# A change to a kernel

A Trainium2 kernel in raw Bass for eight cores. Each change is traced through the code before it is run; then its result is given, and at the end why.

## The inputs

From the reference program:

~~~python
D_MODEL = 4096
BATCH = 4
SEQ = 2048
DEPTH = 1
ATTN_WIDTH = D_MODEL // 2
CONV_WIDTH = D_MODEL - ATTN_WIDTH
MIX_WIDTH = ATTN_WIDTH + CONV_WIDTH
HEAD_DIM = 128
V_HEAD_DIM = 2 * HEAD_DIM
N_DIFF_HEADS = ATTN_WIDTH // V_HEAD_DIM
CONV_GROUP = 128
N_CONV_GROUPS = CONV_WIDTH // CONV_GROUP
CONV_TAPS = 31
ROPE_THETA = 500000.0
ROPE_DIM = HEAD_DIM // 4
D_FF = -(-8 * D_MODEL // (3 * 256)) * 256
Q_BLOCK = 128
Q_COLS = N_DIFF_HEADS * 2 * HEAD_DIM
K_COLS = N_DIFF_HEADS * 2 * HEAD_DIM
V_COLS = N_DIFF_HEADS * V_HEAD_DIM
GLU_COLS = 2 * CONV_WIDTH
N_IN = Q_COLS + K_COLS + V_COLS + GLU_COLS
DEEPNORM_ALPHA = (2 * DEPTH) ** 0.25
DEEPNORM_BETA = (8 * DEPTH) ** -0.25
LN_EPS = 1e-5
MAX_POS_OFFSET = 1024
kernel_name = 'hybrid_diffattn_conformer_deepnorm'
def setup_inputs(seed: int = 0) -> dict:
    key = jax.random.key(seed)
    ks = jax.random.split(key, 24)
    f32 = jnp.float32
    L, D, F = DEPTH, D_MODEL, D_FF
    def nrm(k, shape, scale):
        return jax.random.normal(k, shape, f32) * scale
    x = nrm(ks[0], (BATCH, SEQ, D), 1.0)
    offset = jax.random.randint(ks[1], (BATCH, 1), 0, MAX_POS_OFFSET, dtype=jnp.int32)
    positions = offset + jnp.arange(SEQ, dtype=jnp.int32)[None, :]
    w_in = nrm(ks[2], (L, D, N_IN), D ** -0.5)
    b_glu = nrm(ks[3], (L, GLU_COLS), 0.02)
    conv_w = nrm(ks[4], (L, CONV_TAPS, CONV_WIDTH), CONV_TAPS ** -0.5)
    conv_b = nrm(ks[5], (L, CONV_WIDTH), 0.02)
    conv_ln_g = 1.0 + nrm(ks[6], (L, CONV_WIDTH), 0.02)
    conv_ln_b = nrm(ks[7], (L, CONV_WIDTH), 0.02)
    lam_q1 = nrm(ks[8], (L, HEAD_DIM), 0.1)
    lam_k1 = nrm(ks[9], (L, HEAD_DIM), 0.1)
    lam_q2 = nrm(ks[10], (L, HEAD_DIM), 0.1)
    lam_k2 = nrm(ks[11], (L, HEAD_DIM), 0.1)
    subln_g = 1.0 + nrm(ks[12], (L, V_HEAD_DIM), 0.02)
    w_o = nrm(ks[13], (L, MIX_WIDTH, D), MIX_WIDTH ** -0.5 * DEEPNORM_BETA)
    ln1_g = 1.0 + nrm(ks[14], (L, D), 0.02)
    ln1_b = nrm(ks[15], (L, D), 0.02)
    w_gate = nrm(ks[16], (L, D, F), D ** -0.5)
    w_up = nrm(ks[17], (L, D, F), D ** -0.5)
    w_down = nrm(ks[18], (L, F, D), F ** -0.5 * DEEPNORM_BETA)
    ln2_g = 1.0 + nrm(ks[19], (L, D), 0.02)
    ln2_b = nrm(ks[20], (L, D), 0.02)
    return {'x': x, 'positions': positions, 'w_in': w_in, 'b_glu': b_glu,
            'conv_w': conv_w, 'conv_b': conv_b, 'conv_ln_g': conv_ln_g, 'conv_ln_b': conv_ln_b,
            'lam_q1': lam_q1, 'lam_k1': lam_k1, 'lam_q2': lam_q2, 'lam_k2': lam_k2,
            'subln_g': subln_g, 'w_o': w_o, 'ln1_g': ln1_g, 'ln1_b': ln1_b,
            'w_gate': w_gate, 'w_up': w_up, 'w_down': w_down, 'ln2_g': ln2_g, 'ln2_b': ln2_b}
~~~

## The kernel

This version passes the check below. Parts that the changes do not touch are left out, as marked.

~~~python
import itertools
import math
import numpy as np
import concourse.bass as bass
import concourse.mybir as mybir
from concourse.bass_utils import run_bass_kernel_spmd
F32 = mybir.dt.float32
BF16 = mybir.dt.bfloat16
I32 = mybir.dt.int32
AF = mybir.ActivationFunctionType
ALU = mybir.AluOpType
AX = mybir.AxisListType
D = 4096
S = 2048
B = 4
TA = 1088
TB = S - TA
# ... lines 18 to 20 left out
KS = 4
KL = 14
NS = (NFB - KL) // KS
NP1 = 8
ALPHA = 2.0 ** 0.25
# ... lines 26 to 30 left out
W_K = 16
# ... lines 32 to 56 left out
class Buf:
    __slots__ = ("name", "writer", "readers", "sem", "cnt", "tw", "tr", "we")
    def __init__(self, name):
        self.name = name
        self.writer = None
        self.readers = []
# ... lines 63 to 67 left out
class SemPool:
# ... lines 69 to 74 left out
    def get(self):
        if self.i == len(self.sems):
            self.sems.append(self.nc.alloc_semaphore(name=f"s{self.i}"))
# ... lines 78 to 81 left out
class Prog:
# ... lines 83 to 89 left out
        self.waited = {e: {} for e in self.eng}
# ... lines 91 to 95 left out
    def buf(self, name, dma=False):
        b = Buf(f"{name}#{self.nid}")
        self.nid += 1
        if dma:
            b.sem = self.sempool.get()
            self.dmabufs.append(b)
        return b
    def _waits(self, eng, toks):
# ... lines 104 to 108 left out
        for t in toks:
            if t is None:
                continue
            key, sem, val, src = t
# ... lines 113 to 118 left out
        for key, (sem, val) in best.items():
            w[key] = val
            out.append((sem, val))
# ... lines 122 to 136 left out
    def ready(self, reads, writes, eng="pe"):
# ... lines 138 to 143 left out
    def _time(self, eng, reads, writes, cost):
        t0 = max(self.clock[eng], self.ready(reads, writes, eng))
# ... lines 146 to 153 left out
    def op(self, eng, fn, reads=(), writes=(), cost=0.2):
        toks = self._deps(reads, writes)
        waits = self._waits(eng, toks)
        self.ecnt[eng] += 1
        tok = ("e_" + eng, self.esem[eng], self.ecnt[eng], eng)
        self.q[eng].append((waits, [fn], (self.esem[eng], 1)))
        self._time(eng, reads, writes, cost)
        self._update(tok, reads, writes)
    def snapshot(self):
        toks = []
        for e in COMPUTE:
            if self.ecnt[e]:
                toks.append(("e_" + e, self.esem[e], self.ecnt[e], "bar"))
        for b in self.dmabufs:
            if b.cnt:
                toks.append(("d_" + b.name, b.sem, b.cnt, "bar"))
        return toks
    def dma(self, queue, fns, reads, writes, owner, nbytes=0, extra=()):
        toks = self._deps(reads, writes) + list(extra)
        waits = self._waits(queue, toks)
        owner.cnt += 16 * len(fns)
        tok = ("d_" + owner.name, owner.sem, owner.cnt, "dma")
        self.q[queue].append((waits, list(fns), (owner.sem, 16)))
        t0 = max(self.clock[queue], self.ready(reads, writes, queue))
        self.clock[queue] = t0 + 0.1 * len(fns)
        if queue == "pool":
            d = max(self.dq.get(queue, 0.0), t0) + nbytes / 315e3
            t1 = d + 2.0
        else:
            d = max(self.dq.get(queue, 0.0), t0) + nbytes / 200e3
            t1 = d + 3.0
        self.dq[queue] = d
        for b in reads:
            b.tr = max(b.tr, t1)
        for b in writes:
            b.tw = t1
            b.tr = 0.0
            b.we = "dma"
        self._update(tok, reads, writes)
# ... lines 193 to 196 left out
    def fence(self, targets, toks=None):
        toks = self.snapshot() if toks is None else toks
        for e in targets:
            self.pending[e] = self.pending[e] + list(toks)
# ... lines 201 to 211 left out
def dvc(n):
    return (150.0 + 1.042 * n) * 1e-3
def acc_(n):
    return (190.0 + 0.834 * n) * 1e-3
class Mem:
# ... lines 217 to 219 left out
        self.cur = base
        self.top = top
    def at(self, name, shape, dt, off):
        n = int(np.prod(shape[1:])) * (2 if dt == BF16 else 4)
        assert off + n <= self.top, (self.tag, name, off, n, self.top)
        return self.nc.alloc_sbuf_tensor_at(self.tag + name, list(shape), dt, offset=off), (off + n + 31) // 32 * 32
    def new(self, name, shape, dt):
        t, self.cur = self.at(name, shape, dt, self.cur)
        return t
def build_variant(nc, P, env, kind):
    tag = "ab"[kind]
    T = TB if kind else TA
    XN = XB0 if kind else TA
    XO = TA - XB0 if kind else 0
    Q0 = TA if kind else 0
    KEYS = S if kind else TA
    G = T // 2
    NCH = 1 if G <= 512 else 2
    CW = G // NCH
    wst, xto, xtp, posb, cst, tmp, yt = (env[k] for k in ("wst", "xto", "xtp", "posb", "cst", "tmp", "yt"))
    kts, qts, vsd, cvd, mts, hsd, rsd, PS = (env[k] for k in ("kts", "qts", "vsd", "cvd", "mts", "hsd", "rsd", "PS"))
    M = Mem(nc, tag, (nc.sbuf_base + 63) // 64 * 64, nc.sbuf_top)
# ... lines 242 to 253 left out
    KR = [CSTb, SETb]
    SLOT0 = M.cur
    SL = [M.at(f"sl{i}", [128, 4096], BF16, SLOT0 + 8192 * i)[0] for i in range(8)]
    SLh = [[P.buf(f"sl{i}{h}", dma=True) for h in range(2)] for i in range(8)]
    XOFF = SLOT0 + 8 * 8192
    XSZ = max(32 * XN * 2, 32 * G * 4)
    ROFF = XOFF + XSZ
    assert XOFF + 32 * T * 4 <= nc.sbuf_top and 32 * T * 4 <= XSZ + 64 * G * 2 + 8192
    XT, xe = M.at("xt", [128, 32, XN], BF16, XOFF)
    XTg = [P.buf(f"xt{k}", dma=True) for k in range(8)]
    BK = [PS[:, 512 * i:512 * (i + 1)] for i in range(8)]
    BKb = [P.buf(f"bk{i}") for i in range(8)]
    class Ring:
# ... lines 267 to 271 left out
        def next(self):
            r = self.ids[self.i % len(self.ids)]
            self.i += 1
            return r
    ringsl = Ring(range(4))
    ringgl = Ring(range(4, 8))
    def slot_half(s, half, widx, src_half=None):
# ... lines 279 to 282 left out
    def load_slot(widx, ring=ringsl):
        s = ring.next()
        for half in range(2):
# ... lines 286 to 293 left out
    NVST = 4
    VST = [m1.new(f"vst{i}", [128, 256], BF16) for i in range(NVST)]
    VSTb = [P.buf(f"vst{i}", dma=True) for i in range(NVST)]
    if kind:
        COSP = m1.new("cosp", [128, 1024], F32)
        SINP = m1.new("sinp", [128, 1024], F32)
        COSPb = P.buf("cossinp")
        p2_start = m1.cur
    COS = m1.new("cos", [128, XN], F32)
    SIN = m1.new("sin", [128, XN], F32)
    COSb = P.buf("cossin")
    if not kind:
        p2_start = m1.cur
# ... lines 307 to 329 left out
    up = [SLh[i][h] for i in range(4) for h in range(2)]
    def sop(eng, fn, reads=(), writes=(), cost=1.2):
        P.op(eng, fn, reads=[CSTb, TMPb, SCRb] + list(reads), writes=[SCRb, SETb] + up + list(writes), cost=cost)
# ... lines 333 to 381 left out
    class Job:
# ... lines 383 to 388 left out
        def part(self, k0, k1):
# ... lines 390 to 399 left out
            rd = [XTg[g] for g in range(k0 // 4, (k1 + 3) // 4)]
# ... lines 401 to 440 left out
    def rope(b1, b2, x0, n, CO, SI, cb, dst, dlist, d0, scale):
        y1, y2 = stgi[0] % NSTG, (stgi[0] + 1) % NSTG
        stgi[0] += 2
        p1, p2 = BK[b1][:, 0:n], BK[b2][:, 0:n]
# ... lines 445 to 458 left out
    def qk(wbase, o, dram, dlist, chunks, CO, SI, cb, scale, ring, first=None, part=None):
        dst = dram[o]
# ... lines 461 to 485 left out
    def vpanel(h, tiles, ring, kmaj=False):
# ... lines 487 to 553 left out
    for half in range(2):
# ... lines 555 to 557 left out
        for _ in range(4):
# ... lines 559 to 568 left out
        if sum(2 for _ in js) >= 8:
            break
    for _ in kmajor([j for q in js for j in q[2:]]):
# ... lines 572 to 576 left out
        for _ in glu(g, gs[g], pre_done[g]):
            pump()
    ringp1 = Ring(range(4, 8))
# ... lines 580 to 599 left out
        for _ in ogen:
# ... lines 601 to 607 left out
        for _ in glu(g):
            pump()
    ringp1.ids = [0, 1, 5, 6, 7] if kind else [0, 1]
# ... lines 611 to 636 left out
    gview = lambda ap: ap.rearrange("p (c w) -> p c w", c=NCH)
    glslots = [SLh[i][h] for i in range(4, 8) for h in range(2)]
    def conv_ln():
        SB = [[2, 3], [6, 7]] if NCH == 2 else [[2], [4]]
        QB = [4, 5] if NCH == 2 else [3]
        def load(gi, g):
            P.dma("sp", [lambda e: e.dma_start(out=CV[:, g, :], in_=cvd[g, :, gi * G:(gi + 1) * G])], reads=[CVD[g]],
                  writes=[CVb[g]] + (glslots if gi == 0 else []), owner=CVb[g], nbytes=256 * G)
        def stats(gi, g):
            x = g % 2
            sb = SB[gi]
            yield ("until", P.ready([CVb[g]], [SQb[x]], "act"))
            P.op("act", lambda e: e.activation(out=SQ[x][:, :], in_=CV[:, g, :], func=AF.Square), reads=[CVb[g]], writes=[SQb[x]], cost=acc_(G))
            def fn(e):
                for c in range(NCH):
                    e.matmul(BK[sb[c]][:, 0:CW], lhsT=ONESC[:, :], rhs=CV[:, g, c * CW:(c + 1) * CW], start=(g == 0), stop=(g == 15))
                for c in range(NCH):
                    ins = e.matmul(BK[QB[c]][:, 0:CW], lhsT=ONESC[:, :], rhs=SQ[x][:, c * CW:(c + 1) * CW], start=(g == 0), stop=(g == 15))
                return ins
            rd, wr = [CVb[g], SQb[x]] + KR, [BKb[b] for b in sb + QB]
            yield rd, wr, lambda: P.op("pe", fn, reads=rd, writes=wr, cost=2 * mmc(G))
        def var(gi):
            sb = SB[gi]
            for c in range(NCH):
                cs = slice(c * CW, (c + 1) * CW)
                P.op("act", lambda e, c=c, cs=cs: e.activation(out=VAR[:, cs], in_=BK[sb[c]][:, 0:CW], func=AF.Square), reads=[BKb[sb[c]]], writes=[VARb], cost=acc_(CW))
                P.op("dve", lambda e, c=c, cs=cs: e.tensor_tensor(out=VAR[:, cs], in0=BK[QB[c]][:, 0:CW], in1=VAR[:, cs], op=ALU.subtract),
                     reads=[BKb[QB[c]], VARb], writes=[VARb], cost=dvc(CW))
            P.op("act", lambda e: e.activation(out=VAR[:, :], in_=VAR[:, :], func=AF.Sqrt, bias=EPSC[:, 0:1], scale=1.0), reads=[VARb] + KR, writes=[VARb], cost=acc_(G) + 1.4)
            P.op("dve", lambda e: e.reciprocal(out=VAR[:, :], in_=VAR[:, :]), reads=[VARb], writes=[VARb], cost=6.5e-3 * G)
        def norm(gi, g):
            x = g % 2
            sb = SB[gi]
            mean = PS[:, 512 * sb[0]:512 * (sb[-1] + 1)].rearrange("p (c w) -> p c w", c=NCH)[:, :, 0:CW]
            P.op("dve", lambda e: e.tensor_tensor(out=gview(YT[x][:, :]), in0=gview(CV[:, g, :]), in1=mean, op=ALU.subtract),
                 reads=[CVb[g]] + [BKb[b] for b in sb], writes=[YTb[x]], cost=dvc(G))
            P.op("dve", lambda e: e.tensor_tensor(out=YT[x][:, :], in0=YT[x][:, :], in1=VAR[:, :], op=ALU.mult),
                 reads=[YTb[x], VARb], writes=[YTb[x]], cost=dvc(G))
            P.op("act", lambda e: e.activation(out=MS[x][:, :], in_=YT[x][:, :], func=AF.Silu,
                                               scale=CST[:, C_CLNG + g:C_CLNG + g + 1], bias=CST[:, C_CLNB + g:C_CLNB + g + 1]),
                 reads=[YTb[x]] + KR, writes=[MSb[x]], cost=acc_(G) + 0.2)
            P.dma("sp", [lambda e: e.dma_start(out=mts[16 + g, :, gi * G:(gi + 1) * G], in_=MS[x][:, :])], reads=[MSb[x]], writes=[MTC[gi][g]], owner=MSb[x], nbytes=256 * G)
        ahead = 3
        for g in range(16 + ahead):
            if g < 16:
                while not conv_end[g]:
                    yield ("conv",)
                yield ("until", conv_end[g])
                load(0, g)
            if g >= ahead:
                yield from stats(0, g - ahead)
        yield None
        var(0)
        for g in range(16 + ahead):
            if g < 16:
                yield None
                norm(0, g)
                load(1, g)
            if g >= ahead:
                yield from stats(1, g - ahead)
        yield None
        var(1)
# ... lines 699 to 704 stand in the diff
        qe = min((q // 128 + 1) * 128, Q0 + T)
        qtiles.append((q, qe - q))
# ... lines 707 to 719 stand in the diff
    p3 = Mem(nc, tag + "p3", SLOT0 + 4 * 8192, SLOT0 + 8 * 8192)
    ER = [[p3.new(f"er{i}{m}", [128, 512], F32) for m in range(2)] for i in range(NEP)]
    PR_ = [p3.new(f"pr{i}", [128, 512], BF16) for i in range(NP_)]
# ... lines 723 to 728 stand in the diff
    PTb = [P.buf("pt") for _ in range(2)]
    SMn = ("nmx", "sum", "w", "lam", "f", "ss", "rs", "rr")
    SMb = [{n: P.buf(n) for n in SMn} for _ in range(4)]
    MTA = [P.buf(f"mta{h}") for h in range(8)]
    eri, pri, pti = [0], [0], [0]
    SPAIR = [2, 4]
    BT, BO = 6, 7
    loaded = set()
    held = [None, None]
    att_fence = [None]
    def head_load(h):
        if h in loaded or h > 7:
            return
        loaded.add(h)
# ... lines 743 to 745 left out
        def gather(dst, dram, n):
            fns = []
            for m in range(2):
                c = 2 * h + m
                o, j = c // 8, c % 8
                for r0, r1, s0 in ((0, 16, 16 * j), (16, 32, 128 + 16 * j), (32, 128, 256 + 96 * j)):
                    fns.append(lambda e, m=m, o=o, r0=r0, r1=r1, s0=s0: e.dma_start(out=dst[r0:r1, m, 0:n], in_=dram[o, s0:s0 + r1 - r0, 0:n]))
            return fns
        o = h // 4
        P.dma("sp", gather(QTH[x], qts, T), reads=QD[o], writes=[QTHb[x]], owner=QTHb[x], nbytes=512 * T, extra=ex)
        P.dma("sp", gather(KTH[x], kts, KEYS), reads=KD[o], writes=[KTHb[x]], owner=KTHb[x], nbytes=512 * KEYS, extra=ex)
        nf = KEYS // 128
        fns = [lambda e, i=i: e.dma_start(out=VH[x][:, i:i + 8, :], in_=vsd[h, 128 * i:128 * (i + 8), :].rearrange("(t p) c -> p t c", p=128))
               for i in range(0, nf, 8)]
        if KEYS % 128:
            fns.append(lambda e: e.dma_start(out=VH[x][0:KEYS % 128, nf, :], in_=vsd[h, 128 * nf:KEYS, :]))
        P.dma("sp", fns, reads=VD[h], writes=[VHb[x]], owner=VHb[x], nbytes=512 * KEYS, extra=ex)
    class Step:
        def __init__(self, h, i, idx):
            self.h, self.x = h, h % 2
            self.qs, self.nq = qtiles[i]
            self.q0 = self.qs - Q0
# ... lines 768 to 777 left out
        def qk(self, ci, p):
# ... lines 779 to 781 left out
            rd, wr = [QTHb[x], KTHb[x]] + KR, [BKb[bk], BKb[bk + 1]]
            def emit():
                diag = c0 <= self.dk0 < c0 + w
                for m in range(2):
                    def fn(e, m=m):
                        ins = e.matmul(BK[bk + m][0:nq, 0:w], lhsT=QTH[x][:, m, self.q0:self.q0 + nq], rhs=KTH[x][:, m, c0:c0 + w],
                                       start=True, stop=not diag)
                        if diag:
                            dw = self.kend - self.dk0
                            off = self.qs - self.dk0
                            ins = e.matmul(BK[bk + m][0:nq, self.dk0 - c0:self.kend - c0], lhsT=IDENT[:, off:off + nq], rhs=MASK[:, 0:dw],
                                           start=False, stop=True)
                        return ins
                    P.op("pe", fn, reads=rd, writes=[BKb[bk + m]], cost=mmc(w) + (0.08 if diag else 0))
# ... lines 796 to 814 left out
        def factors(self):
# ... lines 816 to 818 left out
            mm = sm[0:nq, 32:34]
# ... lines 820 to 851 left out
        def tr(self, ci):
# ... lines 853 to 856 left out
            rd, wr = [PRb[pr]] + KR, [BKb[BT]]
            def emit():
                def fn(e):
                    for j in range(nj):
                        kw = min(128, w - 128 * j)
                        ins = e.matmul(BK[BT][0:kw, j * 128:j * 128 + nq], lhsT=PR_[pr][0:nq, j * 128:j * 128 + kw], rhs=IDENT[0:nq, 0:nq],
                                       start=True, stop=True)
                    return ins
                P.op("pe", fn, reads=rd, writes=wr, cost=nj * 0.081)
            return rd, wr, emit
        def trout(self, ci):
# ... lines 868 to 874 left out
            src = BK[BT][0:kw, 0:nj * 128].rearrange("p (j q) -> p j q", j=nj)[:, :, 0:nq]
            P.op("act", lambda e: e.activation(out=PT[pt][0:kw, 0:nj, 0:nq], in_=src, func=AF.Copy),
                 reads=[BKb[BT]], writes=[PTb[pt]], cost=acc_(nj * nq))
        def pv(self, ci):
            x, nq = self.x, self.nq
            c0, w = self.chunks[ci]
            assert held[x] == self.h
# ... lines 882 to 884 left out
            rd, wr = [PTb[pt], VHb[x]], [BKb[BO]]
            def emit():
                def fn(e):
                    for j in range(nj):
                        kw = min(128, w - 128 * j)
                        ins = e.matmul(BK[BO][0:nq, 0:256], lhsT=PT[pt][0:kw, j, 0:nq], rhs=VH[x][0:kw, c0 // 128 + j, :],
                                       start=(ci == 0 and j == 0), stop=(lastc and j == nj - 1))
                    return ins
                P.op("pe", fn, reads=rd, writes=wr, cost=nj * mmc(256))
            return rd, wr, emit
        def post_a(self):
            nq, sm, sb, y = self.nq, self.sm, self.sb, self.y
            P.op("act", lambda e: e.activation(out=OC[y][0:nq, :], in_=BK[BO][0:nq, 0:256], func=AF.Copy),
                 reads=[BKb[BO]], writes=[OCb[y]], cost=acc_(256))
        def post_b(self):
            nq, sm, sb, y = self.nq, self.sm, self.sb, self.y
            P.op("act", lambda e: e.activation(out=ON[y][0:nq, :], in_=OC[y][0:nq, :], func=AF.Square, accum_out=sm[0:nq, 36:37]),
                 reads=[OCb[y]], writes=[ONb[y], sb["ss"]], cost=acc_(256) + 0.2)
# ... lines 903 to 908 left out
        def post_d(self):
            nq, sm, sb, y = self.nq, self.sm, self.sb, self.y
            P.op("dve", lambda e: e.scalar_tensor_tensor(out=ON[y][0:nq, :], in0=OC[y][0:nq, :], scalar=sm[0:nq, 38:39], in1=G8[0:nq, :],
                                                         op0=ALU.mult, op1=ALU.mult),
                 reads=[OCb[y], sb["rr"]] + KR, writes=[ONb[y]], cost=dvc(256) + 0.06)
        def ot(self):
            nq, y = self.nq, self.y
            rd, wr = [ONb[y]] + KR, [BKb[BT]]
            def emit():
                def fn(e):
                    for c in range(2):
                        ins = e.matmul(BK[BT][:, c * 128:c * 128 + nq], lhsT=ON[y][0:nq, c * 128:(c + 1) * 128], rhs=IDENT[0:nq, 0:nq],
                                       start=True, stop=True)
                    return ins
                P.op("pe", fn, reads=rd, writes=wr, cost=0.162)
# ... lines 924 to 936 stand in the diff
        work = []
        idx = 0
        for h in range(8):
            for i in range(len(qtiles)):
                st = Step(h, i, idx)
                idx += 1
                work += [(st, ci) for ci in range(len(st.chunks))]
# ... lines 944 to 949 stand in the diff
            p, er = slot % 2, slot % NEP
            if cur:
                if ci == 0 and st.q0 == 0:
                    if not has(st.h):
                        yield ("need", st.h)
                    head_load(st.h)
# ... lines 956 to 961 stand in the diff
                yield t.ot()
                t.otout()
            fa, facs = facs, None
            if fa:
                for f in fa[1][0]:
                    f()
            if cur:
                st.mx(ci, p)
            tq, trq = trq, []
            for t, c in tq:
                yield t.tr(c)
            if fa:
                for f in fa[1][1]:
                    f()
            nq_, norm = norm, []
            for t, stage in nq_:
                (t.post_a, t.post_b, t.post_c)[stage]()
                if stage < 2:
                    norm.append((t, stage + 1))
                else:
                    t.post_d()
                    otq.append(t)
            for t, c in pvq:
                yield t.pv(c)
                if c == len(t.chunks) - 1:
                    norm.append((t, 0))
            pvq = []
            if cur:
                st.exp(ci, p, er)
            for t, c in tq:
                t.trout(c)
                pvq.append((t, c))
            n = 0
            while comb and (n == 0 or len(comb) > 4):
                t, c = comb.pop(0)
                t.combine(c)
                trq.append((t, c))
                n += 1
                if n == 1 and len(comb) <= 4:
                    break
            if fa:
                for f in fa[1][2]:
                    f()
                comb += [(fa[0], c) for c in range(len(fa[0].chunks))]
# ... lines 1006 to 1060 stand in the diff
            self.bufs = [BKb[b] for b in banks]
            self.ap = PS[:, 512 * banks[0]:512 * (banks[-1] + 1)].rearrange("p (c w) -> p c w", c=NCH)[:, :, 0:CW]
        def mm(self, c):
            return BK[self.banks[c]][:, 0:CW]
    class Units:
        def __init__(self, groups):
            self.u = [Unit(g) for g in groups]
            self.i = 0
            self.pin = set()
        def next(self):
            while True:
                k = self.i % len(self.u)
                self.i += 1
                if k not in self.pin:
# ... lines 1075 to 1081 stand in the diff
        if nxt[0] is None:
            for r in fl[0]:
                nxt[0] = r
                break
            else:
                nxt[0] = False
        return nxt[0]
    def fill_step():
        if not fill_peek():
            return False
        nxt[0] = None
        fill_peek()
        return True
    def weave(gen):
        for ms in gen:
            if ms is None:
# ... lines 1098 to 1107 left out
            if ms[0] == "until":
                while P.clock["pe"] < ms[1] and fill_step():
                    pass
# ... lines 1111 to 1115 left out
            rd, wr, emit = ms
            while True:
                pe = P.clock["pe"]
                ra = P.ready(rd, wr)
# ... lines 1120 to 1127 left out
    if kind:
        while fill_step():
            pass
        ringp1.ids = list(range(8))
        for _ in vpanel(7, own_v, ringp1, kmaj=True):
            pass
        first = [load_slot(W_K + i) for i in range(4)]
        for _ in load_x(xtp, 1024):
            pass
        for _ in qk(W_K, 0, kts, KD[0], prev_k, COSP, SINP, COSPb, 1.0, ringp1, first):
            pass
        done.add(("pk", 0))
        ringp1.ids = [0, 1]
# ... lines 1141 to 1143 left out
    P.fence(("act", "dve"), att_fence[0])
    weave(attention())
    while fill_step():
        pass
    ringsl.ids = list(range(5))
    snap3 = P.snapshot()
    S0 = SLOT0 + 5 * 8192
    GB = (G * 4 + 31) // 32 * 32
    f0 = S0
    XRES, AST, SQC = [None] * 2, [None] * 2, [None] * 2
    for i in range(2):
        XRES[i], f0 = M.at(f"xres{i}", [128, G], F32, f0)
        AST[i], f0 = M.at(f"ast{i}", [128, G], F32, f0)
    SUMV, f0 = M.at("sumv", [128, G], F32, f0)
    SQV, f0 = M.at("sqv", [128, G], F32, f0)
    LTMP, f0 = M.at("ltmp", [128, G], F32, f0)
    HRB = KS * T * 2
    HR0 = SLOT0 + 4 * 8192
    RS0 = HR0 + 2 * HRB
    E0 = RS0 + 2 * T * 4
    assert f0 <= E0
    HID = [None] * 2
    for i in range(2):
        SQC[i], E0 = M.at(f"sqc{i}", [128, G], F32, E0)
        HID[i], E0 = M.at(f"hid{i}", [128, G], BF16, E0)
    assert E0 <= SLOT0 + 8 * 8192
    XRESb = [P.buf("xres", dma=True) for _ in range(2)]
    ASTb = [P.buf("ast", dma=True) for _ in range(2)]
    SQCb = [P.buf("sqc") for _ in range(2)]
    HIDb = [P.buf("hid", dma=True) for _ in range(2)]
    SUMVb, SQVb, LSTb = P.buf("sumv"), P.buf("sqv"), P.buf("lst")
    P.fence(("act", "dve", "sp", "pool"), snap3)
    UN = Units([[i] for i in range(8)] if NCH == 1 else [[2 * i, 2 * i + 1] for i in range(4)])
    GV = lambda t: gview(t[:, :])
    ln = dict(SUMV=SUMV, SQV=SQV, LTMP=LTMP, SQC=SQC, SUMVb=SUMVb, SQVb=SQVb, LSTb=LSTb, SQCb=SQCb)
    def ln_accum(dc, A, Ab):
        x = dc % 2
        SU, SV, SC = ln["SUMV"], ln["SQV"], ln["SQC"]
        SUb, SVb, SCb = ln["SUMVb"], ln["SQVb"], ln["SQCb"]
        if dc == 0:
            P.op("dve", lambda e: e.tensor_copy(out=SU[:, :], in_=A), reads=[Ab], writes=[SUb], cost=dvc(G / 2))
            P.op("act", lambda e: e.activation(out=SV[:, :], in_=A, func=AF.Square), reads=[Ab], writes=[SVb], cost=acc_(G))
        else:
            P.op("dve", lambda e: e.tensor_tensor(out=SU[:, :], in0=SU[:, :], in1=A, op=ALU.add), reads=[Ab, SUb], writes=[SUb], cost=dvc(G))
            P.op("act", lambda e: e.activation(out=SC[x][:, :], in_=A, func=AF.Square), reads=[Ab], writes=[SCb[x]], cost=acc_(G))
            P.op("dve", lambda e: e.tensor_tensor(out=SV[:, :], in0=SV[:, :], in1=SC[x][:, :], op=ALU.add), reads=[SCb[x], SVb], writes=[SVb], cost=dvc(G))
    def ln_mm(u, src, rd):
        def fn(e):
            for c in range(NCH):
                ins = e.matmul(u.mm(c), lhsT=ONESF[:, :], rhs=src[:, c * CW:(c + 1) * CW], start=True, stop=True)
            return ins
        P.op("pe", fn, reads=rd + KR, writes=u.bufs, cost=4 * mmc(G))
    def ln_stats():
        us, uq = UN.next(), UN.next()
        LT, LTb = ln["LTMP"], ln["LSTb"]
        ln_mm(us, ln["SUMV"], [ln["SUMVb"]])
        ln_mm(uq, ln["SQV"], [ln["SQVb"]])
        P.op("act", lambda e: e.activation(out=GV(LT), in_=us.ap, func=AF.Square), reads=us.bufs, writes=[LTb], cost=acc_(G))
        P.op("dve", lambda e: e.tensor_tensor(out=GV(LT), in0=uq.ap, in1=GV(LT), op=ALU.subtract), reads=uq.bufs + [LTb], writes=[LTb], cost=dvc(G))
        P.op("act", lambda e: e.activation(out=LT[:, :], in_=LT[:, :], func=AF.Sqrt, bias=EPSC[:, 0:1], scale=1.0), reads=[LTb] + KR, writes=[LTb], cost=acc_(G) + 1.4)
        P.op("dve", lambda e: e.reciprocal(out=uq.ap, in_=GV(LT)), reads=[LTb], writes=uq.bufs, cost=6.5e-3 * G)
        UN.pin = {UN.u.index(us), UN.u.index(uq)}
        return us, uq
    def ln_norm(A, Ab, us, uq):
# ... lines 1208 to 1214 stand in the diff
        ln_norm(A, ACCb[dc], us, uq)
        P.op("act", lambda e: e.activation(out=HB[gi][:, dc, :], in_=A, func=AF.Identity, scale=CST[:, C_LN1G + dc:C_LN1G + dc + 1],
                                           bias=CST[:, C_LN1B + dc:C_LN1B + dc + 1]), reads=[ACCb[dc]] + KR, writes=[HBb[gi][dc]], cost=acc_(G) + 0.2)
        P.op("act", lambda e: e.activation(out=AST[x][:, :], in_=A, func=AF.Identity, scale=AG1[:, dc:dc + 1], bias=AB1[:, dc:dc + 1]),
             reads=[ACCb[dc]] + KR, writes=[ASTb[x]], cost=acc_(G) + 0.2)
        P.dma("act", [lambda e: e.dma_start(out=rsd[dc, :, gi * G:(gi + 1) * G], in_=AST[x][:, :])], reads=[ASTb[x]], writes=[RSD[gi][dc]], owner=ASTb[x], nbytes=512 * G)
    def xres_load(dc, gi):
        x = dc % 2
        t0 = XO + gi * G
        P.dma("sp", [lambda e: e.dma_start(out=XRES[x][:, :], in_=xres_src[:, dc, t0:t0 + G])], reads=[], writes=[XRESb[x]], owner=XRESb[x], nbytes=512 * G)
    def wo_chunk(dc, gi):
        s = load_slot(W_O + dc)
        x = dc % 2
        if dc == 0:
            xres_load(0, gi)
        if dc < 31:
            xres_load(dc + 1, gi)
        u = UN.next()
        def fn(e):
            for kc in range(32):
                for c in range(NCH):
                    ins = e.matmul(u.mm(c), lhsT=SL[s][:, kc * 128:(kc + 1) * 128], rhs=HB[gi][:, mpos(kc), c * CW:(c + 1) * CW], start=(kc == 0), stop=(kc == 31))
            return ins
        P.op("pe", fn, reads=HBb[gi] + SLh[s], writes=u.bufs, cost=32 * NCH * mmc(CW))
        P.op("dve", lambda e: e.scalar_tensor_tensor(out=gview(ACC[:, dc, :]), in0=GV(XRES[x]), scalar=ALPHA, in1=u.ap, op0=ALU.mult, op1=ALU.add),
             reads=[XRESb[x]] + u.bufs, writes=[ACCb[dc]], cost=dvc(G))
        ln_accum(dc, ACC[:, dc, :], ACCb[dc])
    HSD = [[P.buf("hsd") for _ in range(NFB)] for _ in range(2)]
    hidi = [0]
    def GU(fb, groups):
        sg_, su = load_slot(W_GT + fb), load_slot(W_UP + fb)
        for gi in groups:
            ug, uu = UN.next(), UN.next()
            x = hidi[0] % 2
            hidi[0] += 1
            for s, u in ((sg_, ug), (su, uu)):
                for c in range(NCH):
                    def fn(e, s=s, u=u, c=c, gi=gi):
                        for kc in range(32):
                            ins = e.matmul(u.mm(c), lhsT=SL[s][:, kc * 128:(kc + 1) * 128], rhs=HB[gi][:, kc, c * CW:(c + 1) * CW], start=(kc == 0), stop=(kc == 31))
                        return ins
                    P.op("pe", fn, reads=HBb[gi] + SLh[s], writes=u.bufs, cost=32 * mmc(CW))
            P.op("act", lambda e, x=x, ug=ug: e.activation(out=GV(SQC[x]), in_=ug.ap, func=AF.Silu), reads=ug.bufs, writes=[SQCb[x]], cost=acc_(G))
            P.op("dve", lambda e, x=x, uu=uu: e.tensor_tensor(out=GV(HID[x]), in0=GV(SQC[x]), in1=uu.ap, op=ALU.mult),
# ... lines 1259 to 1273 stand in the diff
    us, uq = ln_stats()
    for k in range(NP1 - 1):
        for dc in range(32 * k // (NP1 - 1), 32 * (k + 1) // (NP1 - 1)):
            ln1_chunk(dc, us, uq, 1)
        GU(k + 1, [0])
    UN.pin = set()
    for fb in range(NP1):
        GU(fb, [1])
    NB = 2 * NCH
    YA, _ = M.at("ya", [128, 32, T], F32, XOFF)
    YAb = [P.buf(f"ya{i}") for i in range(32)]
    HR = [M.at(f"hr{i}", [128, KS, T], BF16, HR0 + HRB * i)[0] for i in range(2)]
    HRb = [P.buf(f"hr{i}", dma=True) for i in range(2)]
    YD = [P.buf(f"yd{q}", dma=True) for q in range(4)]
    bview = lambda ap: ap.rearrange("p (c w) -> p c w", c=NB)
    lnold = SLh[4] + XRESb + ASTb + [SUMVb, SQVb, LSTb]
    wide = [list(range(i, i + NB)) for i in range(0, 8, NB)]
    wi = [0]
    def hid_load(sp):
        P.dma("sp", [lambda e, fi=fi: e.dma_start(out=HR[sp % 2][:, fi, :], in_=hsd[KS * sp + fi, :, :][:, 0:T]) for fi in range(KS)],
              reads=[HSD[gi][KS * sp + fi] for gi in range(2) for fi in range(KS)], writes=[HRb[sp % 2]] + (lnold if sp < 2 else []), owner=HRb[sp % 2],
              nbytes=KS * 256 * T)
    def res_load(q):
        d0 = 8 * q
        old = ACCb if q < 2 else HBb[0] + HBb[1]
        P.dma("sp", [lambda e: e.dma_start(out=YA[:, d0:d0 + 8, :], in_=rsd[d0:d0 + 8, :, 0:T].rearrange("c p t -> p c t"))],
              reads=[RSD[gi][dc] for gi in range(2) for dc in range(d0, d0 + 8)], writes=YAb[d0:d0 + 8] + old, owner=YD[q], nbytes=8 * 512 * T)
# ... lines 1301 to 1309 left out
    order = [(sp, q) for h in range(2) for sp in range(2) for q in range(2 * h, 2 * h + 2)] + [(sp, q) for sp in range(2, NS) for q in range(4)]
    for sp, q in order:
        for _ in range(1):
            s = load_slot(W_DW + 4 * sp + q)
            for dcl in range(8):
                dc = 8 * q + dcl
                banks = wide[wi[0] % len(wide)]
                wi[0] += 1
                def fn(e, banks=banks, s=s, dcl=dcl, sp=sp):
                    for c in range(NB):
                        for fi in range(KS):
                            ins = e.matmul(BK[banks[c]][:, 0:CW], lhsT=SL[s][:, (dcl * KS + fi) * 128:(dcl * KS + fi + 1) * 128],
                                           rhs=HR[sp % 2][:, fi, c * CW:(c + 1) * CW], start=(fi == 0), stop=(fi == KS - 1))
                    return ins
                P.op("pe", fn, reads=[HRb[sp % 2], SLh[s][dcl // 4]], writes=[BKb[b] for b in banks], cost=KS * NB * mmc(CW))
                src = PS[:, 512 * banks[0]:512 * (banks[-1] + 1)].rearrange("p (c w) -> p c w", c=NB)[:, :, 0:CW]
                y = bview(YA[:, dc, :])
                P.op("dve", lambda e, src=src, y=y: e.tensor_tensor(out=y, in0=y, in1=src, op=ALU.add),
                     reads=[YAb[dc]] + [BKb[b] for b in banks], writes=[YAb[dc]], cost=dvc(T))
        if q == 3 and sp + 2 < NS:
            hid_load(sp + 2)
    HF0 = [RS0, HR0]
    HF = [M.at(f"hf{i}", [128, KL, G], BF16, HF0[i])[0] for i in range(2)]
    assert HF0[0] + KL * G * 2 <= SLOT0 + 8 * 8192 and KL * G * 2 <= 2 * HRB
    HFb = [P.buf(f"hf{i}", dma=True) for i in range(2)]
    WP = [M.at(f"wp{i}", [128, KL * 128], BF16, SLOT0 + 4096 * i)[0] for i in range(4)]
    WPb = [P.buf(f"wp{i}", dma=True) for i in range(4)]
    e0 = SLOT0 + 2 * 8192
# ... lines 1338 to 1345 left out
    ln.update(SUMV=T2["s"], SQV=T2["v"], LTMP=T2["l"], SQC=[T2["c0"], T2["c1"]], SUMVb=P.buf("s2"), SQVb=P.buf("v2"), LSTb=P.buf("l2"),
              SQCb=[P.buf("c2") for _ in range(2)])
    for gi in range(2):
        k0 = KS * NS
# ... lines 1350 to 1355 left out
        dc, x = n % 32, n % 4
# ... lines 1357 to 1369 left out
        gi, dc, x = n // 32, n % 32, n % 4
# ... lines 1371 to 1388 left out
    for dc in range(32):
        ln2_chunk(dc, us, uq, 1)
    P.barrier()
def build_program():
    nc = bass.Bass("TRN2", target_bir_lowering=False)
    dr = lambda n, s, dt, kind: nc.dram_tensor(n, s, dt, kind=kind).ap()
    env = dict(
        wst=dr("wst", [NSLOT * 128, 4096], F32, "ExternalInput"),
        xto=dr("xto", [D, TA], F32, "ExternalInput"),
# ... lines 1398 to 1401 left out
        kind=dr("kind", [1, 16], I32, "ExternalInput"),
# ... lines 1403 to 1408 left out
        rsd=dr("rsd", [32, 128, TA], F32, "Internal"),
        mts=dr("mts", [32, 128, TA], BF16, "Internal"),
        PS=nc.alloc_psum_tensor("ps", [128, 4096], F32),
# ... lines 1412 to 1414 left out
    for kind in range(2):
        pool.rewind()
        P = Prog(nc, pool)
# ... lines 1418 to 1465 left out
    for dc in range(32):
# ... lines 1467 to 1470 left out
    for sp in range(NS):
# ... lines 1472 to 1479 left out
def prep_inputs(inp):
# ... lines 1481 to 1500 left out
    for b in range(B):
        posb = np.ascontiguousarray(np.broadcast_to(pos[b][None, :], (128, S)))
        for kind in range(2):
            xto = np.zeros((D, TA), dtype=np.float32)
# ... lines 1505 to 1522 left out
~~~

## The check

Each version is built for the chip and then run in the instruction-level simulator with its race detector on. The run must end, and the outputs must be finite and agree with the reference within bounds. A version can fail by a data race, a semaphore race, a deadlock, NaN or inf, wrong values, a read of memory that it has not written, or a refusal by the build. The simulator fills memory that was never written with NaN and refuses most reads of bytes that still belong to an earlier tile. The race detector takes semaphore waits and drains, with what follows from them, as order. Queue order serves between TensorE's matmuls and transposes, except in the row-tile case below; on another engine it does not order a compute instruction's write after an earlier compute instruction's read, whatever the distance. It also counts as data races, when nothing orders them, two engines on one PSUM bank and 32-partition quadrant, reads included; two matmuls from different row tiles of one tiling mode into one bank and quadrant; and two Pool instructions in which different Q7 cores both read or both write the same 16 partitions, the cores being counted from each operand's start partition. A wait on an engine's compute instruction covers its earlier compute instructions. Most reads of SBUF or PSUM bytes last written under another tensor's name are refused, padding included.

## Change 1, to the kernel above

~~~diff
--- before.py
+++ after.py
@@ -699,6 +699,16 @@
         for g in range(16):
             yield None
             norm(1, g)
+    HB = [M.at(f"hb{i}", [128, 32, G], BF16, ROFF + 64 * G * i)[0] for i in range(2)]
+    ACC, _ = M.at("acc", [128, 32, G], F32, XOFF)
+    HBb = [[P.buf(f"hb{i}{k}") for k in range(32)] for i in range(2)]
+    MHd = [P.buf("mhd", dma=True) for _ in range(3)]
+    ACCb = [P.buf(f"acc{i}") for i in range(32)]
+    NXP = 5 if kind else 2
+    XRESPb = [P.buf("xresp", dma=True) for _ in range(NXP)]
+    RSD = [[P.buf("rsd") for _ in range(32)] for _ in range(2)]
+    mpos = lambda kc: (kc - 16) % 32
+    xres_src = xto.rearrange("(c p) t -> p c t", p=128)
     qtiles = []
     q = Q0
     while q < Q0 + T:
@@ -707,13 +717,20 @@
         q = qe
     NKT = -(-KEYS // 128)
     p2 = Mem(nc, tag + "p2", p2_start, nc.sbuf_top)
-    QTH = [p2.new(f"qth{i}", [128, 2, T], BF16) for i in range(2)]
-    KTH = [p2.new(f"kth{i}", [128, 2, KEYS], BF16) for i in range(2)]
-    VH = [p2.new(f"vh{i}", [128, NKT, 256], BF16) for i in range(2)]
-    MST = [p2.new(f"mst{i}", [128, 2, T], BF16) for i in range(2)]
+    QTH, KTH, VH, MST = [], [], [], []
+    for i in range(2):
+        QTH.append(p2.new(f"qth{i}", [128, 2, T], BF16))
+        KTH.append(p2.new(f"kth{i}", [128, 2, KEYS], BF16))
+        VH.append(p2.new(f"vh{i}", [128, NKT, 256], BF16))
+        MST.append(p2.new(f"mst{i}", [128, 2, T], BF16))
+    assert p2.cur - p2_start >= 0 and ROFF + 64 * G <= p2_start + 4 * T + 4 * KEYS + 512 * NKT + 4 * T
     ON = [p2.new(f"on{i}", [128, 256], BF16) for i in range(2)]
     SMALL = [p2.new(f"small{i}", [128, 40], F32) for i in range(4)]
     XRESP = [p2.new(f"xresp{i}", [128, G], F32) for i in range(2)]
+    if kind:
+        assert p2_start - ROFF >= 36 * G
+        XRESP += [M.at(f"xresp{2 + i}", [128, G], F32, o)[0] for i, o in enumerate((ROFF + 32 * G, XOFF + 128 * G, XOFF + 132 * G))]
+        assert 136 * G <= 64 * XN
     NEP, NP_ = 7, 3
     PT = [p2.new(f"pt{i}", [128, 4, 128], BF16) for i in range(2)]
     OC = [None, p2.new("oc1", [128, 256], F32)]
@@ -723,6 +740,7 @@
     OC[0] = p3.new("oc0", [128, 256], F32)
     OCb = [P.buf(f"oc{i}") for i in range(2)]
     QTHb, KTHb, VHb, MSTb = ([P.buf(n, dma=True) for _ in range(2)] for n in ("qth", "kth", "vh", "mst"))
+    set0 = [QTHb[0], KTHb[0], VHb[0], MSTb[0]]
     ONb = [P.buf("on") for _ in range(2)]
     ERb = [[P.buf("er") for _ in range(2)] for _ in range(NEP)]
     PRb = [P.buf("pr") for _ in range(NP_)]
@@ -924,13 +942,23 @@
             return rd, wr, emit
         def otout(self):
             nq, y, z = self.nq, self.y, self.h % 2
-            src = BK[BT][:, 0:256].rearrange("p (c q) -> p c q", c=2)[:, :, 0:nq]
-            P.op("act", lambda e: e.activation(out=MST[z][:, :, self.q0:self.q0 + nq], in_=src, func=AF.Copy),
-                 reads=[BKb[BT]], writes=[MSTb[z]], cost=acc_(256))
+            view = BK[BT][:, 0:256].rearrange("p (c q) -> p c q", c=2)
+            n0 = min(max(G - self.q0, 0), nq) if self.h == 7 else 0
+            if n0:
+                k0 = mpos(14)
+                P.op("act", lambda e: e.activation(out=HB[0][:, k0:k0 + 2, self.q0:self.q0 + n0], in_=view[:, :, 0:n0], func=AF.Copy),
+                     reads=[BKb[BT]], writes=HBb[0][k0:k0 + 2] + set0, cost=acc_(2 * n0))
+            if n0 < nq:
+                P.op("act", lambda e: e.activation(out=MST[z][:, :, self.q0 + n0:self.q0 + nq], in_=view[:, :, n0:nq], func=AF.Copy),
+                     reads=[BKb[BT]], writes=[MSTb[z]], cost=acc_(2 * (nq - n0)))
             if self.last:
                 h = self.h
-                P.dma("sp", [lambda e: e.dma_start(out=mts[2 * h:2 * h + 2, :, 0:T].rearrange("c d t -> d c t"), in_=MST[z][:, :, :])],
+                t0 = G if h == 7 else 0
+                P.dma("sp", [lambda e: e.dma_start(out=mts[2 * h:2 * h + 2, :, t0:T].rearrange("c d t -> d c t"), in_=MST[z][:, :, t0:T])],
                       reads=[MSTb[z]], writes=[MTA[h]], owner=MSTb[z], nbytes=512 * T)
+    def mix_early():
+        P.dma("sp", [lambda e, q=q: e.dma_start(out=HB[0][:, mpos(q):mpos(q) + 7, :], in_=mts[q:q + 7, :, 0:G].rearrange("c p t -> p c t")) for q in (0, 7)],
+              reads=MTA[0:7], writes=[HBb[0][mpos(k)] for k in range(14)] + set0 + VSTb + [COSPb if kind else COSb], owner=MHd[0], nbytes=14 * 256 * G)
     need = {h: [("pk", h // 4), ("pv", h)] if kind else [("k", h // 4), ("v", h), ("q", h // 4)] for h in range(8)}
     has = lambda h: all(n in done for n in need.get(h, []))
     def attention():
@@ -944,6 +972,7 @@
         comb, trq, pvq, norm, otq = [], [], [], [], []
         facs = None
         slot = since = 0
+        early = [False]
         while slot < len(work) or comb or trq or pvq or norm or otq or facs:
             cur = work[slot] if slot < len(work) else None
             st, ci = cur if cur else (None, None)
@@ -956,6 +985,9 @@
                 since = since + 1 if st.q0 or ci else 0
                 if since >= 8 and st.h < 7 and has(st.h + 1):
                     head_load(st.h + 1)
+                if st.h == 7 and since >= 8 and MTA[6].writer is not None and not early[0]:
+                    early[0] = True
+                    mix_early()
                 yield st.qk(ci, p)
             oq, otq = otq, []
             for t in oq:
@@ -1006,55 +1038,63 @@
             if cur and ci == len(st.chunks) - 1:
                 facs = (st, st.factors())
             slot += 1
-    HB = [M.at(f"hb{i}", [128, 32, G], BF16, ROFF + 64 * G * i)[0] for i in range(2)]
-    ACC, _ = M.at("acc", [128, 32, G], F32, XOFF)
-    HBb = [[P.buf(f"hb{i}{k}") for k in range(32)] for i in range(2)]
-    MHd = [P.buf("mhd", dma=True) for _ in range(2)]
-    ACCb = [P.buf(f"acc{i}") for i in range(32)]
-    XRESPb = [P.buf("xresp", dma=True) for _ in range(2)]
-    mpos = lambda kc: (kc - 16) % 32
-    xres_src = xto.rearrange("(c p) t -> p c t", p=128)
-    def mix_load(half, gi, over=()):
+    def mix_load(half, gi, over=(), place=None):
         tsl = slice(gi * G, (gi + 1) * G)
         k0 = 16 * half
+        hb = gi if place is None else place
         rd = MTC[gi] if half else MTA
-        P.dma("sp", [lambda e, q=q: e.dma_start(out=HB[gi][:, mpos(k0 + 4 * q):mpos(k0 + 4 * q) + 4, :], in_=mts[k0 + 4 * q:k0 + 4 * q + 4, :, tsl].rearrange("c p t -> p c t"))
-                     for q in range(4)], reads=rd, writes=[HBb[gi][mpos(k)] for k in range(k0, k0 + 16)] + list(over), owner=MHd[gi], nbytes=16 * 256 * G)
-    def wo_half(gi, half, units, XR, XRb, first):
-        tsl = slice(gi * G, (gi + 1) * G)
+        P.dma("sp", [lambda e, q=q: e.dma_start(out=HB[hb][:, mpos(k0 + 4 * q):mpos(k0 + 4 * q) + 4, :], in_=mts[k0 + 4 * q:k0 + 4 * q + 4, :, tsl].rearrange("c p t -> p c t"))
+                     for q in range(4)], reads=rd, writes=[HBb[hb][mpos(k)] for k in range(k0, k0 + 16)] + list(over), owner=MHd[1 + hb], nbytes=16 * 256 * G)
+    def wo_half(gi, half, units, XR, XRb, mode):
         k0 = 16 * half
+        hb = gi if mode == "second" else 0
         s = None
         for dc in range(32):
             if dc % 2 == 0:
                 s = ringsl.next()
             hh = dc % 2
+            x = dc % len(XR)
             slot_half(s, hh, W_O + dc, half)
-            if first:
-                x = dc % 2
-                P.dma("sp", [lambda e, x=x, dc=dc: e.dma_start(out=XR[x][:, :], in_=xres_src[:, dc, XO + tsl.start:XO + tsl.stop])], reads=[], writes=[XRb[x]], owner=XRb[x],
-                      nbytes=512 * G)
-            banks = [units.next() for _ in range(NCH)] if first else None
-            u = None if first else units.next()
+            if mode != "second":
+                ah = 3 if len(XR) > 2 else 1
+                for d in (range(ah + 1) if dc == 0 else (dc + ah,) if dc + ah < 32 else ()):
+                    y, t0 = d % len(XR), XO + gi * G
+                    P.dma("sp", [lambda e, y=y, d=d, t0=t0: e.dma_start(out=XR[y][:, :], in_=xres_src[:, d, t0:t0 + G])], reads=[], writes=[XRb[y]] + (XTg if kind and d < 5 else []), owner=XRb[y], nbytes=512 * G)
+            elif gi:
+                if dc == 0:
+                    part_load(0)
+                if dc < 31:
+                    part_load(dc + 1)
+            woven = mode != "second"
+            banks = [units.next() for _ in range(NCH)] if woven else None
+            u = None if woven else units.next()
             for c in range(NCH):
-                out, ob = (BK[banks[c]][:, 0:CW], [BKb[banks[c]]]) if first else (u.mm(c), u.bufs)
+                out, ob = (BK[banks[c]][:, 0:CW], [BKb[banks[c]]]) if woven else (u.mm(c), u.bufs)
                 for k1 in range(0, 16, 4):
-                    rd = [SLh[s][hh]] + [HBb[gi][mpos(k0 + k)] for k in range(k1, k1 + 4)]
+                    rd = [SLh[s][hh]] + [HBb[hb][mpos(k0 + k)] for k in range(k1, k1 + 4)]
                     yield rd, ob
                     def fn(e, out=out, s=s, hh=hh, k1=k1, c=c):
                         for k in range(k1, k1 + 4):
                             ins = e.matmul(out, lhsT=SL[s][:, hh * 2048 + k * 128:hh * 2048 + (k + 1) * 128],
-                                           rhs=HB[gi][:, mpos(k0 + k), c * CW:(c + 1) * CW], start=(k == 0), stop=(k == 15))
+                                           rhs=HB[hb][:, mpos(k0 + k), c * CW:(c + 1) * CW], start=(k == 0), stop=(k == 15))
                         return ins
                     P.op("pe", fn, reads=rd, writes=ob, cost=4 * mmc(CW))
-                if first:
+                if woven:
                     cs = slice(c * CW, (c + 1) * CW)
-                    P.op("dve", lambda e, x=x, cs=cs, out=out, dc=dc: e.scalar_tensor_tensor(out=ACC[:, dc, cs], in0=XR[x][:, cs], scalar=ALPHA, in1=out,
-                                                                                      op0=ALU.mult, op1=ALU.add),
-                         reads=[XRb[x]] + ob, writes=[ACCb[dc]], cost=dvc(CW))
-            if not first:
+                    dst, db = (ACC[:, dc, cs], ACCb[dc]) if mode == "first" else (XR[x][:, cs], XRb[x])
+                    P.op("dve", lambda e, x=x, cs=cs, out=out, dst=dst: e.scalar_tensor_tensor(out=dst, in0=XR[x][:, cs], scalar=ALPHA, in1=out,
+                                                                                              op0=ALU.mult, op1=ALU.add),
+                         reads=[XRb[x]] + ob, writes=[db], cost=dvc(CW))
+            if mode == "memory":
+                P.dma("sp", [lambda e, x=x, dc=dc: e.dma_start(out=rsd[dc, :, G:2 * G], in_=XR[x][:, :])], reads=[XRb[x]], writes=[RSD[1][dc]], owner=XRb[x], nbytes=512 * G)
+            if mode == "second":
                 a = gview(ACC[:, dc, :])
-                P.op("dve", lambda e, a=a, u=u: e.tensor_tensor(out=a, in0=a, in1=u.ap, op=ALU.add), reads=[ACCb[dc]] + u.bufs, writes=[ACCb[dc]], cost=dvc(G))
+                i0, ib = (gview(XR[x][:, :]), [XRb[x]]) if gi else (a, [ACCb[dc]])
+                P.op("dve", lambda e, a=a, u=u, i0=i0: e.tensor_tensor(out=a, in0=i0, in1=u.ap, op=ALU.add), reads=ib + u.bufs, writes=[ACCb[dc]], cost=dvc(G))
                 ln_accum(dc, ACC[:, dc, :], ACCb[dc])
+    def part_load(dc):
+        x = dc % 2
+        P.dma("sp", [lambda e: e.dma_start(out=XRES[x][:, :], in_=rsd[dc, :, G:2 * G])], reads=[RSD[1][dc]], writes=[XRESb[x]], owner=XRESb[x], nbytes=512 * G)
     class Unit:
         def __init__(self, banks):
             self.banks = banks
@@ -1075,7 +1115,10 @@
                     return self.u[k]
     def wo_pre():
         mix_load(1, 0, RTb + STGb + VSTb + [COSPb if kind else COSb])
-        yield from wo_half(0, 1, ringp1, XRESP, XRESPb, True)
+        yield from wo_half(0, 1, ringp1, XRESP, XRESPb, "first")
+        if kind:
+            mix_load(1, 1, place=0)
+            yield from wo_half(1, 1, ringp1, XRESP, XRESPb, "memory")
     fl = [itertools.chain(ogen, () if kind else wo_pre())]
     nxt = [None]
     def fill_peek():
@@ -1208,7 +1251,6 @@
         a = gview(A)
         P.op("dve", lambda e: e.tensor_tensor(out=a, in0=a, in1=us.ap, op=ALU.subtract), reads=[Ab] + us.bufs, writes=[Ab], cost=dvc(G))
         P.op("dve", lambda e: e.tensor_tensor(out=a, in0=a, in1=uq.ap, op=ALU.mult), reads=[Ab] + uq.bufs, writes=[Ab], cost=dvc(G))
-    RSD = [[P.buf("rsd") for _ in range(32)] for _ in range(2)]
     def ln1_chunk(dc, us, uq, gi):
         x = dc % 2
         A = ACC[:, dc, :]
@@ -1259,15 +1301,23 @@
                  reads=[SQCb[x]] + uu.bufs, writes=[HIDb[x]], cost=dvc(G))
             P.dma("sp", [lambda e, x=x, gi=gi: e.dma_start(out=hsd[fb, :, gi * G:(gi + 1) * G], in_=HID[x][:, :])], reads=[HIDb[x]], writes=[HSD[gi][fb]], owner=HIDb[x],
                   nbytes=256 * G)
-    mix_load(0, 0)
-    mix_load(1, 1)
+    if not kind:
+        mix_load(1, 1)
     mix_load(0, 1)
-    for _ in wo_half(0, 0, UN, XRES, XRESb, False):
+    for _ in wo_half(0, 0, UN, XRES, XRESb, "second"):
         pass
     us, uq = ln_stats()
+    second = wo_half(1, 0, UN, XRES, XRESb, "second") if kind else None
     for dc in range(32):
         ln1_chunk(dc, us, uq, 0)
-        wo_chunk(dc, 1)
+        if kind:
+            for _ in range(4 * NCH):
+                next(second)
+        else:
+            wo_chunk(dc, 1)
+    if kind:
+        for _ in second:
+            pass
     UN.pin = set()
     ringsl.ids = list(range(4))
     GU(0, [0])
~~~

### Trace

1. The diff, hunk by hunk.
 - 699: HB, ACC, HBb, MHd (now 3), ACCb, XRESPb (5 for kind 1, else 2), RSD, mpos and xres_src move up.
 - 707: QTH/KTH/VH/MST are interleaved into set 0 and set 1. XRESP gains three tiles for kind 1, at ROFF+32G, XOFF+128G and XOFF+132G.
 - 723: `set0` lists the bufs of set 0.
 - 924: `otout` of head 7 writes HB[0] positions mpos(14).. for columns below G, and the mts store starts at G. `mix_early` is new.
 - 944/956: `early` flag, and the call of mix_early in head 7.
 - 1006: `mix_load` gains `place`. `wo_half` gains modes first/memory/second, prefetch of XR and a store to rsd. `part_load` is new.
 - 1075: wo_pre runs the second half-product for kind 1.
 - 1208: RSD is removed at its old place.
 - 1259: `mix_load(0, 0)` goes, `mix_load(1, 1)` is for kind 0 only, and kind 1 drives `second` by next().

2. Numbers. Kind 0: T=1088, G=544, NCH=2, CW=272. Kind 1: T=960, G=480, NCH=1, CW=480. HB[0] has 32 positions of 2G bytes from ROFF. mpos(0)=16, mpos(7)=23, mpos(14)=30, mpos(16)=0. Conv chunks therefore sit at ROFF..ROFF+32G and attention chunks at ROFF+32G..ROFF+64G.

3. Is every attention chunk of HB[0] still written with `mix_load(0, 0)` gone? mix_early writes positions 16..22 and 23..29, and otout writes 30..31 for q0 < G. For kind 1 the tiles are 64, then seven of 128; tile 4 starts at q0=448 with n0=32, later tiles give n0=0. Columns 0..479 are covered. For kind 0, q0=512 gives n0=32, covering 544.

4. Does mix_early always get emitted? It needs head 7, `since >= 8` and MTA[6] written. `since` resets only at q0=0, ci=0. Assuming chunks of 512 keys, kind 0 has about 15 work items per head and kind 1 about 28. Head 6 drains within a few slots. The call should come, once, by the flag.

5. Do the early writes hit live attention tiles? The assert `ROFF + 64 * G <= p2_start + 4 * T + 4 * KEYS + 512 * NKT + 4 * T` ends HB[0] inside set 0. Head 7 uses x=1, z=1, that is set 1. Both writers list `set0`, so reads by head 6 and its MST[0] store are waited for. head_load stops at h > 7, so set 0 is not refilled.

6. otout operands: ACT reads PSUM bank 6 and writes bf16 SBUF, legal. A tile split between HB[0] and MST[1] at G has both parts read BKb[BT]. The store takes `MST[z][:, :, t0:T]` with t0=G, all written. mts[14:16, :, 0:G] is not written for head 7, and it is not read either: mix_early takes chunks 0..13 and `mix_load(0, 1)` takes columns G..2G.

7. New XRESP tiles. XRESP[3] and [4] lie at XOFF+128G..136G, past the end of ACC (32·G·4 = 128G) and below ROFF by the assert `136 * G <= 64 * XN`. They alias XT; the first five loads list XTg, so reads of XT are waited for.

8. XRESP[2] is at ROFF+32G..ROFF+36G. What else holds those bytes? By step 2 they are exactly HB[0] positions 16 and 17, attention chunks 0 and 1. The first load lists XRb[2] and XTg. The older tenants of the m1 area are waited for by the preceding `mix_load(1, 0, RTb + STGb + VSTb + [COSPb ...])` on the same sp queue, whose waits block later issues. That half closes.

9. Does mix_early wait for XRESP[2]? Its writes are `[HBb[0][mpos(k)] for k in range(14)] + set0 + VSTb + [COSPb ...]`; XRESPb[2] is absent. The XRESP loads and the rsd store in turn name `XRb[y]`, plus XTg, and never HBb[0][16] or [17]. Both DMAs address the same bytes through unrelated bufs, so `_deps` forms no edge.

10. Run wo_pre for kind 1. With len(XR)=5, ah=3: at dc=0 loads d=0..3, then d=dc+3. XR[2] serves dc=2,7,12,17,22,27. In mode "first" each load is followed by a DVE read. In mode "memory" DVE writes XR[2] in place, then `out=rsd[dc, :, G:2 * G], in_=XR[x]` stores it. Reloading XR[2] waits for that store, but after dc=27 there is no d=32, so the dc=27 store has no successor on XRb[2].

11. Could another wait supply order? First case: wo_pre ends before mix_early. The dc=27 store reads XRESP[2] by DMA, mix_early writes it by DMA, both on sp. The Trainium skill's DMA page says placing two DMAs on one queue does not order them; only the completion semaphore does. RSD[1][27] is first waited for by part_load, much later. mix_early waits on MTA, set0, VSTb, COSPb and HBb[0], none carrying that store. Unordered.

12. Second case: wo_pre is under way when mix_early is issued. A later load of XRESP[2] waits on XRb[2]'s writer and readers only, not on MHd[0]; two DMA writes meet unordered, and an XRESP[2] value still in use can be overwritten. Third case: wo_pre starts after mix_early. Then mix_load(1,0) does wait, through VSTb, on mix_early, but XRESP[2] afterwards replaces chunks 0 and 1, and `wo_half(0, 0, ..., "second")` reads bytes last written under xresp2.

13. Which case holds? Where kind 1 appends wo_pre to the filler is left out (1141-1143). Roughly, wo_pre is 2·32·16·0.2 ≈ 205 µs of PE work behind the earlier-token projections, so it probably overlaps head 7 or has at least begun. Its mix_load(1,0) is emitted on the first pull, so the first or second case is likely.

14. Remaining places. `mix_load(1, 1, place=0)` rewrites positions 0..15 under HBb[0], which waits for the first mode's matmuls; owner MHd[1] is distinct from MHd[0] and MHd[2]. In the `second` loop of kind 1, 4 nexts per dc equal its 4 yields; the DVE write of ACC[dc] falls after ln1_chunk(dc, …, 0) and is tracked by ACCb.

15. ln1_chunk writes HB[0][dc] while `second` reads HB[1] positions 16..31, disjoint. UN has 8 units with two pinned, so next() ends. part_load(dc+1) fills XRES[(dc+1)%2], tracked by XRESb, reading RSD[1]; ln1_chunk for gi=0 stores to RSD[0] columns. These hold.

16. Weighing: the riskiest access is mix_early over XRESP[2], and no printed line closes it. In the likely schedules it is an unordered DMA pair on the same SBUF bytes in kind 1, reported before any wrong output. The lesser alternative is a read of HB[0] bytes owned by xresp2. The forecast is a data race.

Verdict before the run: it fails with a data race (chance of passing: 9 in 100).

### Result

The version failed with a data race.

~~~text
RaceCondition: Single-core race (core 0)
WRITE(bxresp2_247) without proper synchronization with prior op WRITE(bhb0_228) that updates s59 to 16, but this WRITE only waited on s59 >= 0. Both are SDMA packets (numbered per (queue, engine) ring, over the whole run, in the order their producers registered them): prior is packets on HWDGE queue of SP (qSPDynamicHW) engines 0,1,2,3,4,5,6,7,8,9,10,11,12,13,14,15 (#307 on engine 0); current is packets on HWDGE queue of SP (qSPDynamicHW) engines 0,1,2,3,4,5,6,7,8,9,10,11,12,13,14,15 (#310 on engine 0): same ring (engine 0), but no packet from #307 up to (not including) #310 carries DMB or WB, [cut]
Prior Instruction I-114749 :  SP DMACopy out=[dt.bfloat16@bhb0_228_set+7680:[[15360, 128], [480, 7], [1, 480]]] in=[dt.bfloat16@mts_set:[[1088, 128], [139264, 7], [1, 480]]] queue=qSPDynamicHW mode=Copy oob_is_err=True cce_op=AluOpType.bypass single_packet=False ant_dge_precooked=True  update:S[s59]+=16
Current Instruction I-114754 :  SP DMACopy out=[dt.float32@bxresp2_247_set:[[480, 128], [1, 480]]] in=[dt.float32@xto_set+3064352:[[1088, 128], [1, 480]]] queue=qSPDynamicHW mode=Copy oob_is_err=True cce_op=AluOpType.bypass single_packet=False ant_dge_precooked=True  update:S[s64]+=16
~~~

## Trying a fix

Step 12's second case. bxresp2_247 is XRESP[2]; bhb0_228 at +7680 = 16·480 is position 16, from mix_early. s59 is MHd[0]'s semaphore. Source offset 3064352 = 22·139264 + 64 + 480: the "memory" load of d=22, 22 % 5 = 2. The second line is cut after "WB,".

~~~diff
--- before.py
+++ after.py
@@ -705,5 +705,5 @@
     MHd = [P.buf("mhd", dma=True) for _ in range(3)]
     ACCb = [P.buf(f"acc{i}") for i in range(32)]
-    NXP = 5 if kind else 2
+    NXP = 4 if kind else 2
     XRESPb = [P.buf("xresp", dma=True) for _ in range(NXP)]
     RSD = [[P.buf("rsd") for _ in range(32)] for _ in range(2)]
@@ -729,6 +729,5 @@
     XRESP = [p2.new(f"xresp{i}", [128, G], F32) for i in range(2)]
     if kind:
-        assert p2_start - ROFF >= 36 * G
-        XRESP += [M.at(f"xresp{2 + i}", [128, G], F32, o)[0] for i, o in enumerate((ROFF + 32 * G, XOFF + 128 * G, XOFF + 132 * G))]
+        XRESP += [M.at(f"xresp{2 + i}", [128, G], F32, o)[0] for i, o in enumerate((XOFF + 128 * G, XOFF + 132 * G))]
         assert 136 * G <= 64 * XN
     NEP, NP_ = 7, 3
@@ -1057,5 +1056,5 @@
             slot_half(s, hh, W_O + dc, half)
             if mode != "second":
-                ah = 3 if len(XR) > 2 else 1
+                ah = 2 if len(XR) > 2 else 1
                 for d in (range(ah + 1) if dc == 0 else (dc + ah,) if dc + ah < 32 else ()):
                     y, t0 = d % len(XR), XO + gi * G
~~~

Kind 1 keeps four XRESP tiles, none inside HB[0]; the two extra ones end at XOFF+136G = XOFF+65280, below ROFF. With ah=2, the load of dc+2 reuses the tile of dc-2, whose store it awaits through XRb. Each extra tile's first load, d=2 and d=3, still lists XTg. No space is added. The remaining risk is a later fault in mix_early or the second halves that this race hid; their printed dependencies look closed. Chance of passing: 77 in 100.

The patched version passed the check.

The run confirms that kind 1 passes once no XRESP tile shares bytes with HB[0]; it was not run on a chip. The patch cures the fault by removing the overlap and adds no order. It gives up the fifth XRESP tile and one step of prefetch (`ah` from 3 to 2). The `ah` hunk was not tested alone, so its need is not proven. No second place with the same slip shows in the printed lines.

## Why change 1 failed

Two writers that reach the same SBUF bytes under different tracking buffers get no edge from `_deps`, and one DMA queue does not order a DMA's write after an earlier DMA's write, as the Trainium skill's DMA page states. In the kernel above, `mix_load(0, 0)` came after attention and XRESP had only its two `p2.new` tiles.

A chip would be harmed: even in issue order, the d=22 load would replace attention chunks that `wo_half(0, 0, ...)` still reads (not run).

The trace in hindsight. Steps 8 and 9 decided it; the message is step 12's second case, in the "memory" pass.

One detail is false. Step 11: "RSD[1][27] is first waited for by part_load". `P.fence(("act", "dve", "sp", "pool"), snap3)` already hands sp the counts of every DMA buf, `XRESPb[2]` included, before any `part_load`. That fence comes after `mix_early`, so it does not order the dc=27 store before `mix_early`. The step's "Unordered" still goes too far: the store reads XRESP[2], and within one ring a later packet's write comes after an earlier packet's read. The pair could be unordered only where its packets on the same bytes take different engines, which the run did not show.

Step 13 rested on left-out lines and a rough cost; the result settles that wo_pre was under way. The other cases, the dc=27 store against `mix_early` and `wo_pre` starting only after `mix_early`, were not reported; the patched version has neither, since no XRESP tile shares HB[0] bytes any more.

To carry over. When scratch tiles are placed by raw offset and another change moves a load of the same region earlier, compare the byte ranges and check that a shared tracking buffer, a fence or another wait orders each pair of accesses that conflict. One DMA queue does not replace it: a ring orders a later write after an earlier read, but nothing after an earlier write, and nothing is ordered across engines.
